# A change to a kernel

A Trainium2 kernel in raw Bass. Each change is traced through the code before it is run; then its result is given, and at the end why.

## The inputs

From the reference program:

~~~python
D_MODEL = 1024
BATCH = 1
SEQ = 512
DEPTH = 2
DEC_BATCH = 8
DEC_SEQ = 1
PAST_LEN = 4096
PAGE_SIZE = 128
MLA_HEADS = 8
Q_RANK = 384
KV_RANK = 256
NOPE_DIM = 64
ROPE_DIM = 32
V_DIM = 64
MLA_WIDTH = MLA_HEADS * V_DIM
ROPE_THETA = 10000.0
Q_BLOCK = 128
GMLP_GROUPS = 8
GMLP_CHUNK = 128
GMLP_WIDTH = 512
GMLP_GDIM = GMLP_WIDTH // GMLP_GROUPS
GLA_HEADS = 4
GLA_DK = 64
GLA_DV = 128
GLA_KW = GLA_HEADS * GLA_DK
GLA_VW = GLA_HEADS * GLA_DV
GLA_GATE_RANK = 16
GLA_TAU = 16.0
GLA_CHUNK = 64
N_BRANCH = 3
D_FF = ((8 * D_MODEL // 3 + 255) // 256) * 256
IN_SPLITS = (Q_RANK, KV_RANK, ROPE_DIM, GMLP_WIDTH, GMLP_WIDTH, GLA_KW, GLA_KW, GLA_VW,
             GLA_GATE_RANK, GLA_VW, N_BRANCH * D_MODEL)
D_IN = sum(IN_SPLITS)
kernel_name = 'hybrid_mla_gmlp_gla_decoder_step'
~~~

The reference program's inputs, by name, type and shape:

~~~text
x_prompt: float32 [1, 512, 1024]
x_sample: float32 [8, 1, 1024]
cache_ckv: float32 [2, 320, 128, 256]
cache_krope: float32 [2, 320, 128, 32]
state_gla: float32 [2, 8, 4, 64, 128]
page_table: int32 [8, 32]
g_mix: float32 [2, 1024]
w_in: float32 [2, 1024, 6320]
g_q: float32 [2, 384]
w_uq: float32 [2, 384, 8, 96]
g_kv: float32 [2, 256]
w_uk: float32 [2, 256, 8, 64]
w_uv: float32 [2, 256, 8, 64]
g_v: float32 [2, 512]
b_v: float32 [2, 512]
w_s: float32 [2, 8, 128, 128]
b_s: float32 [2, 8, 128]
w_a2: float32 [2, 16, 256]
b_a: float32 [2, 256]
g_gla: float32 [2, 128]
w_pa: float32 [2, 512, 1024]
w_pb: float32 [2, 512, 1024]
w_pc: float32 [2, 512, 1024]
w_o: float32 [2, 1024, 1024]
g_ffn: float32 [2, 1024]
w_gu: float32 [2, 1024, 5632]
w_down: float32 [2, 2816, 1024]
g_final: float32 [1024]
~~~

## The kernel

This version passes the check below. Parts that the changes do not touch are left out, as marked.

~~~python
import numpy as np
from contextlib import ExitStack
import concourse.bass as bass
from concourse import mybir
F32, F32R, BF16, I32 = mybir.dt.float32, mybir.dt.float32r, mybir.dt.bfloat16, mybir.dt.int32
ALU, ACT, AX = mybir.AluOpType, mybir.ActivationFunctionType, mybir.AxisListType
D, TP, TS, DEPTH, DEC = 1024, 512, 8, 2, 8
T, HT = TP + TS, (TP + TS) // 2
KD = D // 128
PAGE, NPG = 128, 32
H, QR, KVR, NOPE, ROPE = 8, 384, 256, 64, 32
GW, GH, GV = 512, 4, 128
# ... lines 13 to 16 left out
SC = float((NOPE + ROPE) ** -0.5)
NEG = -1e30
LEVELS = [64, 32, 16, 8, 4, 2, 1]
POFF = {3: 0, 0: 512, 2: 640, 1: 1024}
# ... lines 21 to 28 stand in the diff
PROMPT_FILLERS = ("v3", "u0", "u1", "u2", "u3")
def constants():
    pos = np.concatenate([np.arange(TP), np.full(TS, NPG * PAGE)]).astype(np.float32)
    inv = np.power(np.float32(10000.0), -np.arange(16, dtype=np.float32) * np.float32(2.0) / np.float32(32.0)).astype(np.float32)
    ang = (pos[None, :] * inv[:, None]).astype(np.float32)
    cos, sin = np.cos(ang), np.sin(ang)
    cos2, sin2 = np.concatenate([cos, cos]), np.concatenate([-sin, sin])
    one = np.ones((64, T), np.float32)
    rot = np.concatenate([one, cos2, sin2, cos2, sin2, one, cos2, cos2, cos2, cos2, sin2, sin2, sin2, sin2])
    rot = rot.reshape(4, 128, T).transpose(1, 0, 2).reshape(128, 4 * T)
    i = np.arange(128)
    ident = np.eye(128)
    neg = np.where(i[None, :] <= i[:, None], 0.0, NEG)
# ... lines 42 to 52 stand in the diff
        g = p % 32 // 8
        if g < 2:
# ... lines 55 to 61 stand in the diff
    per_layer = [v[n].reshape(DEPTH, -1, 128) for n in names]
    last = np.stack([v["g_final"].reshape(-1, 128)] * DEPTH)
    return np.ascontiguousarray(np.concatenate(per_layer + [last], axis=1).transpose(0, 2, 1))
def spatial_rows(v):
    bias = v["b_s"].reshape(DEPTH, 4, 2, 128).transpose(0, 2, 1, 3).reshape(DEPTH, 2, 512)
    first = v["w_s"][:, :, 0, 0].reshape(DEPTH, 4, 2).transpose(0, 2, 1)
    return np.ascontiguousarray(np.repeat(np.concatenate([bias, first], axis=2), 64, axis=1))
# ... lines 69 to 117 left out
def laid_out(v):
    v = {n: (x.reshape(DEPTH, x.shape[1], -1) if n in ("w_uq", "w_uk", "w_uv") else x) for n, x in v.items()}
    out = constants()
    out["gains"] = gain_columns(v)
    out["spatial"] = spatial_rows(v)
    out["x_t"] = np.ascontiguousarray(np.concatenate([v["x_prompt"][0], v["x_sample"][:, 0]]).T
# ... lines 124 to 134 stand in the diff
    out["page_order"] = np.ascontiguousarray(table.reshape(1, -1))
    for n in ("state_gla", "w_uv", "w_a2"):
        out[n] = v[n]
# ... lines 138 to 150 left out
    def mark(self, key, event=None, by=1):
        sem = self.sem(key)
        self.count[key] += by
        self.last = (key, self.count[key])
        if event is not None:
            assert (self.layer, event) not in self.at, event
            self.at[self.layer, event] = self.last
        return sem, by
    def same(self, event, other):
        self.at[self.layer, event] = self.at[self.layer, other]
    def upto(self, event):
        if not self.known:
            return self.sem("x_loaded"), 16
        key, value = self.known[self.layer, event] if (self.layer, event) in self.known else self.known[-1, event]
        return self.sem(key), value
# ... lines 166 to 168 left out
def plan():
    groups, slabs, narrow = ["n1"], [], set()
# ... lines 171 to 191 left out
    for h in range(8):
        if h < 7:
            scores(h + 1)
        if h:
            groups.append(f"o{h - 1}")
        groups.append(f"pt{h}a")
        if h < 5:
# ... lines 199 to 206 stand in the diff
        if h + 3 < 8:
            lin(f"q{h + 3}")
    groups.extend(["bv", "Sn", "o7"])
    wide = len(groups)
# ... lines 211 to 257 left out
    for m in range(8):
        groups.append(f"dn{m}")
        if m == 1:
            groups.append("nx")
# ... lines 262 to 268 stand in the diff
        return {"v": [3, 4], "u": [3, 4], "q": [6, 7], "k": [2], "o": [5]}.get(g[0])
    if len(g) == 3 and g[0] == "s" and g[1].isdigit():
# ... lines 271 to 274 left out
def places(groups, narrow):
    at, before, held, turn = {}, {}, {}, 0
    for g in groups:
# ... lines 278 to 291 left out
        elif g in narrow:
            banks = [2 * (turn % 3), 2 * (turn % 3) + 1][:1 if g[:2] == "mx" else 2]
            turn = (turn % 3 + 1) % 3
        else:
            banks = [2 * turn, 2 * turn + 1]
            turn = (turn + 1) % 4
        at[g] = banks[0]
        before[g] = sorted({held[b] for b in banks if b in held}, key=groups.index)
# ... lines 300 to 316 left out
def trunk(nc, a, known):
    groups, slabs, narrow = plan()
    first_bank, before = places(groups, narrow)
    si = {n: i for i, (n, _) in enumerate(slabs)}
    stack = ExitStack()
    with stack:
        S = Signals(nc, stack, known)
        mark, upto, own = S.mark, S.upto, S.own
        cursor = [(nc.sbuf_base + 31) // 32 * 32]
        top = [0]
        def sb(name, shape, dt=F32):
            size = int(np.prod(shape[1:])) * mybir.dt.size(dt)
            t = nc.alloc_sbuf_tensor_at(name, shape, dt, offset=cursor[0])
            cursor[0] += (size + 31) // 32 * 32
            top[0] = max(top[0], cursor[0])
            return t
# ... lines 333 to 337 left out
        cursor[0] = raw_at
# ... lines 339 to 343 left out
        ones, ident = sb("ones", [128, 128]), sb("ident", [128, 128])
        identb, negb = sb("identb", [128, 128], BF16), sb("negb", [128, 128], BF16)
# ... lines 346 to 352 stand in the diff
        cursor[0] = x_at
        brh[1], brl[1] = sb("hbh", [128, 4, T], F32R), sb("hbl", [128, 4, T], F32R)
        cursor[0] = x_at
        brh[0], brl[0] = sb("hah", [128, 4, T], F32R), sb("hal", [128, 4, T], F32R)
        cursor[0] = fixed
        oah, oal = sb("oah", [128, 4, TP], F32R), sb("oal", [128, 4, TP], F32R)
        mix_at = fixed + 16640
        cursor[0] = mix_at
        macc = sb("macc", [128, KD, T])
        after_acc = cursor[0]
        cursor[0] = mix_at
        ckvf, krot = sb("ckvf", [128, 2, T]), sb("krot", [128, T])
# ... lines 365 to 369 left out
        assert cursor[0] <= after_acc
        cursor[0] = after_acc
        smp, qsf = sb("smp", [8, 288]), sb("qsf", [128, H, TS])
        sample_at = cursor[0]
        rotk = sb("rotk", [128, 2, T])
# ... lines 375 to 390 stand in the diff
        nmx = [sb(f"nmx{i}", [128, 4]) for i in range(2)]
        rsum = [sb(f"rsum{i}", [128, 4]) for i in range(2)]
        rrec = [sb(f"rrec{i}", [128, 4]) for i in range(2)]
# ... lines 394 to 400 stand in the diff
        cursor[0] = tail_at
        wsT = sb("wsT", [128, 8, 128])
        bsb, w00 = sb("bsb", [128, 4, 128]), sb("w00", [128, 4])
# ... lines 404 to 423 stand in the diff
        pTn = sb("pTn", [8, 128])
# ... lines 425 to 431 stand in the diff
        assert cursor[0] <= tail_at, (cursor[0], tail_at)
        cursor[0] = fixed
# ... lines 434 to 436 left out
        assert cursor[0] <= mix_at
        cursor[0] = after_acc
# ... lines 439 to 444 left out
        cursor[0] = late
        Vsel = sb("Vsel", [8, 2, DEC, 128])
        AT, atmp = sb("AT", [128, 2, 4, 128]), sb("atmp", [128, 2, 4, 128])
        cursor[0] -= 4096
        S0 = sb("S0", [128, DEC, 128])
        S1 = sb("S1", [128, DEC, 128])
        Vt, kbt = sb("Vt", [128, 4, 2, 128]), sb("kbt", [128, 4, 128])
# ... lines 452 to 457 stand in the diff
        mh = sb("mh", [128, KD, T], F32R)
        cursor[0] = after_c
        ml = sb("ml", [128, KD, T], F32R)
        cursor[0] = fixed
# ... lines 462 to 465 left out
        def bank(g, b=0):
            return PS[:, first_bank[g] + b, :]
# ... lines 468 to 479 left out
        def wait_slab_used(eng, who, i):
            name, last = slabs[i]
            is_last = i + 1 >= len(slabs) or slabs[i + 1][1] != last
            eng.wait_ge(*upto(f"pe {last}" if is_last else f"read {name}"))
        def load_slab(act, i, l):
            last = S.last
            n = slab_columns(slabs[i][0])
            act.dma_start(raw[i % RAW_RING][:, 0:n], a["wpack"][bass.ds(l, 1), :, slab_at[i]:slab_at[i] + n].rearrange("a p m -> p (a m)")).then_inc(*mark(f"raw_loaded{i % RAW_RING}", f"raw {i}", 16))
# ... lines 488 to 495 left out
        def _(dve):
# ... lines 497 to 530 left out
            def normed(n, src, gain, dh, dl, prefix, place=None):
                pend = []
                for k in range(n):
# ... lines 534 to 538 left out
                    dve.scalar_tensor_tensor(y, src(k), gn[:, gain + k:gain + k + 1], rs[:, :], ALU.mult, ALU.mult).then_inc(*mark("value_ready", f"y {prefix}{k}"))
                    pend.append((k, y))
                    if len(pend) == 2:
                        kk, yy = pend.pop(0)
# ... lines 543 to 545 left out
            def evac(g, dst, src, e=None):
                dve.wait_ge(*upto(f"pe {g}"))
                dve.tensor_copy(dst, src).then_inc(*mark("dve_evac", e or f"free {g}"))
# ... lines 549 to 554 left out
            dve.wait_ge(*upto("ld ident"))
# ... lines 556 to 559 left out
            dve.tensor_scalar(ptab[:, :], ptab[:, :], 0, pool_pages - 1, ALU.max, ALU.min).then_inc(*mark("setup_step", "pages clamped"))
            dve.wait_ge(*upto("ld neg"))
# ... lines 562 to 565 left out
            for l in range(DEPTH):
                S.enter(l)
                split[0] = 0
                dve.wait_ge(*upto("ld gains"))
# ... lines 570 to 578 left out
                dve.wait_ge(*upto("ld rot"))
                dve.wait_ge(*upto("pe krA"))
                dve.tensor_tensor(halves(krt[:, :]), pair("krA"), halves(rotk[:, 0, :]), ALU.mult).then_inc(*mark("dve_evac", "free krA"))
                weights(si["krB"])
                dve.wait_ge(*upto("pe krB"))
                dve.tensor_tensor(halves(krot[:, :]), pair("krB"), halves(rotk[:, 1, :]), ALU.mult).then_inc(*mark("dve_evac", "free krB"))
# ... lines 585 to 587 left out
                dve.tensor_tensor(krot[:, :], krt[:, :], krot[:, :], ALU.add).then_inc(*mark("value_ready", "krot"))
# ... lines 589 to 596 left out
                for i, g in enumerate(("v01", "v23")):
                    lo(g, [(vl[:, 2 * i:2 * i + 2, :], pair(g, 512), vh[:, 2 * i:2 * i + 2, :])])
                dve.wait_ge(*upto("pe smpT"))
                dve.wait_ge(*own())
# ... lines 601 to 606 stand in the diff
                    dve.wait_ge(*upto(f"pe q{h}"))
                    y = ynext()
                    dve.tensor_tensor(halves(y[:, :]), pair(f"q{h}"), halves(rot[:, e, :]), ALU.mult).then_inc(*mark("value_ready", f"y q{h}"))
                    dve.wait_ge(*upto(f"y q{h}"))
                    dve.wait_ge(*own())
                    dve.tensor_copy(qsf[:, h, :], y[:, TP:T]).then_inc(*mark("dve_evac", f"qs {h}"))
                    lo(f"q{h}", [(qxl[e][:, :], y[:, :], qxh[e][:, :])])
                def keys(j):
# ... lines 615 to 650 left out
                def centred():
                    dve.wait_ge(*upto("pe bm"))
                    dve.wait_ge(*upto("act vf"))
                    for i in range(4):
                        ins = dve.scalar_tensor_tensor(halves(vf[:, i, :]), pair("bm"), -1.0 / GW, halves(vf[:, i, :]),
                                                       ALU.mult, ALU.add)
                        ins.then_inc(*mark("value_ready", f"vc {i}" if i < 3 else "free bm"))
                def latent_queries():
                    dve.wait_ge(*upto("pe q7"))
                    dve.wait_ge(*upto("pe k3"))
                    dve.memset(qlz[:, :, :, :], 0.0).then_inc(*mark("dve_step"))
# ... lines 662 to 672 stand in the diff
                queries(1)
                keys(0)
# ... lines 675 to 679 left out
                for h in range(8):
# ... lines 681 to 688 left out
                        weights(si[PROMPT_FILLERS[h]])
                    elif h == 5:
# ... lines 691 to 698 stand in the diff
                    if h + 3 < 8:
                        queries(h + 3)
                dve.wait_ge(*upto("ld ws"))
                dve.tensor_tensor(wsT[:, :, :], wsT[:, :, :], tri[:, :].unsqueeze(1).broadcast_to([128, 8, 128]), ALU.mult).then_inc(*mark("value_ready", "wsT"))
                rsqrt("bv", GW, 1e-5)
                dve.wait_ge(*upto("pe Sn"))
                dve.tensor_tensor(sn8[:, :], bank("Sn")[:, 0:8], newm[:, 0:8], ALU.add).then_inc(*mark("dve_evac", "free Sn"))
# ... lines 706 to 714 left out
                def key_maximum(n):
                    dve.wait_ge(*upto(f"free K{n}"))
                    dve.tensor_reduce(mxs[:, n:n + 1], scs[:, 512 * n:512 * n + 512], AX.X, ALU.max).then_inc(*mark("dve_evac", f"max K{n}"))
                def spatial():
                    dve.wait_ge(*upto("act uf"))
                    pend = []
                    for i in range(4):
# ... lines 722 to 726 left out
                        dve.tensor_tensor(y[:, 0:TP].rearrange("p (c t) -> p c t", c=4),
                                          bank(f"mx{i}").rearrange("p (c t) -> p c t", c=4),
                                          bsb[:, i, :].unsqueeze(1).broadcast_to([128, 4, 128]), ALU.add).then_inc(*mark("dve_evac", f"free mx{i}"))
# ... lines 730 to 749 left out
                dve.tensor_reduce(mxs[:, 8:9], sn8[:, :], AX.X, ALU.max).then_inc(*mark("dve_step"))
# ... lines 751 to 755 left out
                def merged(j, m):
                    dve.wait_ge(*upto(f"sig {j}{m}"))
                    dve.wait_ge(*upto(f"pe P{j}{m}"))
                    if j == 1:
                        dve.tensor_tensor(halves(macc[:, m, :]), pair(f"P1{m}"), halves(gsig[m % 2][:, :]), ALU.mult).then_inc(*mark("dve_evac", f"free P1{m}"))
                        return
                    dve.wait_ge(*own())
                    dve.tensor_tensor(halves(gtmp[:, :]), pair(f"P{j}{m}"), halves(gsig[m % 2][:, :]), ALU.mult).then_inc(*mark("dve_evac", f"free P{j}{m}"))
# ... lines 764 to 769 left out
                for c in range(8):
                    if c < 7:
                        if c:
                            dve.wait_ge(*upto(f"read V{8 * c - 1}"))
# ... lines 774 to 783 left out
                dve.tensor_scalar(rec[:, 2:4], newm[:, 8:10], rec[:, 1:2], None, ALU.mult).then_inc(*mark("dve_step"))
# ... lines 785 to 788 left out
                dve.scalar_tensor_tensor(Oacc[:, :], bank("O")[:, 256:512], rec[:, 3:4], Oacc[:, :], ALU.mult, ALU.add).then_inc(*mark("dve_evac", "free O"))
                def sample_output():
                    dve.wait_ge(*upto("pe oh"))
                    src = bank("oh")[:, 0:64].rearrange("p (m e b) -> p e m b", e=2, b=8)
# ... lines 793 to 795 left out
                    ins.then_inc(*mark("dve_evac", "free oh"))
                    dve.wait_ge(*upto("ha back"))
                    lo("ysm", [(brl[0][:, :, TP:T], ysm[:, :, :], brh[0][:, :, TP:T])])
                for p in range(2):
                    dve.wait_ge(*upto(f"pe a{p}"))
                    dve.tensor_scalar(halves(bA[:, :]), pair(f"a{p}"), gn[:, B_A + p:B_A + p + 1], 0.0, ALU.add, ALU.min).then_inc(*mark("value_ready", f"zmin {p}"))
# ... lines 802 to 807 left out
                    dve.tensor_tensor(bA[:, :], bA[:, :], rs0[:, :], ALU.subtract).then_inc(*mark("dve_step"))
# ... lines 809 to 831 left out
                    dve.tensor_copy(Vt[:, :, :, :].rearrange("p (a c) v w -> p a (c v w)", a=2), pair(f"Vt{p}", 512)).then_inc(*mark("dve_evac", f"free Vt{p}"))
                    dve.wait_ge(*upto(f"free gq{p}"))
                    dve.wait_ge(*upto(f"free gk{p}"))
                    def masked_in(n):
                        dve.wait_ge(*upto(f"pe A{p}{n}"))
                        m = lev[:, n, :].unsqueeze(1).broadcast_to([128, 4, 128])
                        for e in range(2):
                            src = bank(f"A{p}{n}", e).rearrange("p (c t) -> p c t", c=4)
# ... lines 840 to 847 left out
                    def exponents(n):
                        L = LEVELS[n]
                        bv = b[:, 0:TP].rearrange("p (n two t) -> p n two t", two=2, t=L)
# ... lines 851 to 874 left out
                    bv = b[:, 0:TP].rearrange("p (c t) -> p c t", c=4)
# ... lines 876 to 902 left out
                    dve.tensor_copy(kvs[:, :, :].rearrange("p a b -> p (a b)"), bank(f"Ks{p}")[0:8, 0:384]).then_inc(*mark("dve_evac", f"free Ks{p}"))
# ... lines 904 to 945 left out
                    dve.tensor_tensor(halves(xT[:, m, :]), pair(f"wo{m}"), halves(xT[:, m, :]), ALU.add).then_inc(*mark("dve_evac", f"free wo{m}"))
# ... lines 947 to 966 left out
                    dve.tensor_tensor(halves(xT[:, m, :]), pair(f"dn{m}"), halves(xT[:, m, :]), ALU.add).then_inc(*mark("dve_evac", f"free dn{m}"))
# ... lines 968 to 983 left out
        def _(act):
# ... lines 985 to 1034 left out
            for l in range(DEPTH):
# ... lines 1036 to 1069 left out
                def exps(h):
# ... lines 1071 to 1074 left out
                    for n, i in enumerate((3, 0, 2, 1)):
                        w = 128 * (i + 1)
                        src = {3: bank(f"s{h}a"), 0: bank(f"s{h}a", 1)[:, 0:128], 2: bank(f"s{h}a", 1)[:, 128:512],
# ... lines 1078 to 1271 left out
        def _(pe):
# ... lines 1273 to 1275 left out
            def begin(g):
                assert groups[done_groups[0]] == g, (g, groups[done_groups[0]])
                for held in before[g]:
                    pe.wait_ge(*upto(last_read(held)))
                done_groups[0] += 1
# ... lines 1281 to 1284 left out
            def linear(g, parts, xh, xl, c0=0, full=T, ready=None):
# ... lines 1286 to 1288 left out
                for n in parts:
# ... lines 1290 to 1301 left out
                    if n != parts[-1]:
                        ins.then_inc(*mark("slab_read", f"read {n}"))
                ins.then_inc(*mark("group_ready", f"pe {g}"))
            nsq = [0]
            def add_square(g, first, last):
# ... lines 1307 to 1311 left out
                if last:
                    ins.then_inc(*mark("group_ready", f"pe {g}"))
# ... lines 1314 to 1320 left out
            def turn(out, in_):
                n = in_.shape[0]
                return pe.transpose(out, in_, ident[0:n, 0:n])
            pe.wait_ge(*upto("ld ident"))
# ... lines 1325 to 1331 left out
            for l in range(DEPTH):
# ... lines 1333 to 1350 left out
                for i, g in enumerate(("v01", "v23")):
# ... lines 1352 to 1358 left out
                    ins.then_inc(*mark("group_ready", f"pe {g}"))
                begin("smpT")
                pe.wait_ge(*upto("krot"))
                for k in range(2):
                    turn(bank("smpT")[0:8, 128 * k:128 * k + 128], ckvf[:, k, TP:T])
                turn(bank("smpT")[0:8, 256:384], krot[:, TP:T]).then_inc(*mark("group_ready", "pe smpT"))
# ... lines 1365 to 1368 left out
                def scores(h):
# ... lines 1370 to 1374 left out
                    for i, g, b, c in ((3, "a", 0, 0), (0, "a", 1, 0), (2, "a", 1, 128), (1, "b", 0, 0)):
# ... lines 1376 to 1379 left out
                        if i == 2:
                            ins.then_inc(*mark("group_ready", f"pe s{h}a"))
                    ins.then_inc(*mark("group_ready", f"pe s{h}b"))
                def turn_probs(h, half):
                    e = h % 2
                    if half == "a":
# ... lines 1386 to 1391 left out
                        ins.then_inc(*mark("group_ready", f"pe pt{h}a"))
                    else:
# ... lines 1394 to 1397 left out
                        ins.then_inc(*mark("group_ready", f"pe pt{h}b"))
                def pv(h):
# ... lines 1400 to 1403 left out
                    for s in range(4):
                        w = 512 - 128 * s
                        x = [PTh[:, TOFF[s]:TOFF[s] + w], PTl[:, TOFF[s]:TOFF[s] + w]]
                        ins = passes(bank(f"o{h}")[:, 128 * s:512], [vh[:, s, m], vl[:, s, m]], x, s, s == 0, s == 3)
                    ins.then_inc(*mark("group_ready", f"pe o{h}"))
                def latent_queries():
                    begin("ql")
# ... lines 1411 to 1432 stand in the diff
                query(0)
                query(1)
                key(0)
# ... lines 1436 to 1438 left out
                pe.wait_ge(*upto("lo krot"))
# ... lines 1440 to 1442 left out
                for h in range(8):
# ... lines 1444 to 1450 left out
                    elif h == 5:
                        begin("bm")
                        pe.wait_ge(*upto("act vf"))
                        for k in range(4):
                            for b in range(2):
                                ins = pe.matmul(bank("bm", b)[:, 0:HT], ones[:, :], vf[:, k, HT * b:HT * b + HT], start=k == 0, stop=k == 3)
# ... lines 1457 to 1464 stand in the diff
                    if h + 3 < 8:
                        query(h + 3)
# ... lines 1467 to 1473 stand in the diff
                            ins = pe.matmul(bank("Sn")[32 * bj:32 * bj + 32, 0:8], qlz[:, kk, 4 * g + bj, :], kn[:, kk, :],
                                            start=(g, kk) == (0, 0), stop=(g, kk) == (1, 2))
                ins.then_inc(*mark("group_ready", "pe Sn"))
                pv(7)
                def keys(col):
                    n = col // 4
                    if col % 4 == 0:
                        begin(f"K{n}")
                    out = bank(f"K{n}")[:, 128 * (col % 4):128 * (col % 4) + 128]
# ... lines 1483 to 1492 stand in the diff
                        ins.then_inc(*mark("group_ready", f"pe K{n}"))
                        S.same(f"read K{2 * col + 1}", f"pe K{n}")
                def turn_scores(c):
                    begin(f"pt{c}n")
# ... lines 1497 to 1499 left out
                    ins.then_inc(*mark("group_ready", f"pe pt{c}n"))
                def values(col):
                    c = col // 4
                    pe.wait_ge(*upto(f"free pt{c}n"))
                    for g in range(2):
# ... lines 1505 to 1510 left out
                        if u < 63:
                            ins.then_inc(*mark("values_read", f"read V{u}"))
                    if col == 31:
                        ins.then_inc(*mark("group_ready", "pe O"))
                def turn_values():
                    for k, g in enumerate(("vt01", "vt23")):
# ... lines 1517 to 1523 left out
                        ins.then_inc(*mark("group_ready", f"pe {g}"))
                def mix_tokens():
                    pe.wait_ge(*upto("wsT"))
                    pe.wait_ge(*upto("free vt23"))
                    for i in range(4):
# ... lines 1529 to 1535 left out
                        ins.then_inc(*mark("group_ready", f"pe mx{i}"))
# ... lines 1537 to 1549 left out
                turn(bank("pn")[0:8, 0:128], sn8[:, :]).then_inc(*mark("group_ready", "pe pn"))
# ... lines 1551 to 1573 left out
                def sample_output():
                    begin("oh")
                    pe.wait_ge(*upto("free Ot"))
                    pe.wait_ge(*upto("ld wuvf"))
# ... lines 1578 to 1582 left out
                    ins.then_inc(*mark("group_ready", "pe oh"))
                for p in range(2):
                    begin(f"a{p}")
                    pe.wait_ge(*upto("free ga"))
                    pe.wait_ge(*upto("ld wa2"))
# ... lines 1588 to 1590 left out
                    ins.then_inc(*mark("group_ready", f"pe a{p}"))
                    gq, gk = gqs[p], gks[p]
                    gate(0, 4 * p)
                    if p == 0:
# ... lines 1595 to 1598 left out
                        ins.then_inc(*mark("group_ready", "pe Ot"))
# ... lines 1600 to 1608 left out
                    ins.then_inc(*mark("group_ready", f"pe Vt{p}"))
                    for n in range(8):
# ... lines 1611 to 1618 left out
                        ins.then_inc(*mark("group_ready", f"pe A{p}{n}"))
# ... lines 1620 to 1627 left out
                    ins.then_inc(*mark("group_ready", f"pe Kt{p}"))
# ... lines 1629 to 1635 left out
                    ins.then_inc(*mark("group_ready", f"pe U{p}"))
# ... lines 1637 to 1647 left out
                    ins.then_inc(*mark("group_ready", f"pe oc{p}"))
# ... lines 1649 to 1652 left out
                    ins.then_inc(*mark("group_ready", f"pe Ks{p}"))
# ... lines 1654 to 1660 left out
                    ins.then_inc(*mark("group_ready", f"pe Us{p}"))
# ... lines 1662 to 1668 left out
                    ins.then_inc(*mark("group_ready", f"pe os{p}"))
# ... lines 1670 to 1696 left out
        def _(sp):
            S.last = None
            S.enter(-1)
# ... lines 1700 to 1711 stand in the diff
                S.enter(l)
                sp.dma_start(gn[:, :], a["gains"][bass.ds(l, 1), :, :].rearrange("a p c -> p (a c)")).then_inc(*mark("gains_loaded", "ld gains", 16))
                sp.dma_start(rot[:, :, :], a["c_rot"][:, 0:2 * T].rearrange("p (a t) -> p a t", a=2)).then_inc(*mark("rot_loaded", None, 16))
                sp.dma_start(rotk[:, :, :], a["c_rot"][:, 2 * T:4 * T].rearrange("p (a t) -> p a t", a=2)).then_inc(*mark("rot_loaded", "ld rot", 16))
                sp.dma_start(a["x_keep"], xT[:, :, :]).then_inc(*mark("x_kept", "x kept", 16))
                sp.dma_start(wsT[:, :, :], a["w_sT"][bass.ds(l, 1), :, :, :].rearrange("a s g t -> s (a g) t")).then_inc(*mark("ws_loaded", None, 16))
                sp.dma_start(bsb[:, :, :], a["spatial"][bass.ds(l, 1), :, 0:512].rearrange("a p (g t) -> p (a g) t", g=4)).then_inc(*mark("ws_loaded", None, 16))
                sp.dma_start(w00[:, :], a["spatial"][bass.ds(l, 1), :, 512:516].rearrange("a p c -> p (a c)")).then_inc(*mark("ws_loaded", "ld ws", 16))
                sp.wait_ge(*upto("y ckvn1"))
                sp.dma_start(a["new_ckv_prompt"][bass.ds(l, 1), :, :, :].rearrange("a p k t -> p (a k) t"), ckvf[:, :, 0:TP]).then_inc(*mark("ckv_stored", "out ckv", 16))
                sp.wait_ge(*upto("krot"))
                sp.dma_start(a["new_krope_prompt"][bass.ds(l, 1), :, :].rearrange("a p t -> p (a t)"), krot[0:32, 0:TP]).then_inc(*mark("kr_stored", "out kr", 16))
                sp.wait_ge(*upto("free smpT"))
                sp.dma_start(a["new_ckv_sample"][bass.ds(l, 1), :, 0, :].rearrange("a b r -> b (a r)"), smp[:, 0:256]).then_inc(*mark("smp_stored", None, 16))
                sp.dma_start(a["new_krope_sample"][bass.ds(l, 1), :, 0, :].rearrange("a b r -> b (a r)"), smp[:, 256:288]).then_inc(*mark("smp_stored", "out smp", 16))
# ... lines 1727 to 1740 stand in the diff
                            sp.dma_start(wuvf[:, :, :], a["w_uv"][bass.ds(l, 1), :, :].rearrange("a (k p) m -> p (a k) m", p=128)).then_inc(*mark("wuvf_loaded", "ld wuvf", 16))
# ... lines 1742 to 1749 stand in the diff
                        sp.dma_start(a["new_gmlp_v_sample"][bass.ds(l, 1), :, :, :].rearrange("a p k b -> p (a k) b"), vf[:, :, TP:T]).then_inc(*mark("vs_stored", "out vs", 16))
                for i in range(16):
# ... lines 1752 to 1758 stand in the diff
                                *mark(f"values_loaded{u % V_SLOTS}", f"values {u}" if bj == 3 else None, 16))
                sp.wait_ge(*upto("pe P17"))
# ... lines 1761 to 1763 left out
                sp.dma_start(wa2[:, :], a["w_a2"][bass.ds(l, 1), :, :].rearrange("a r c -> r (a c)")).then_inc(*mark("wa2_loaded", "ld wa2", 16))
                sp.dma_start(lev[:, :, :], a["c_lev"].rearrange("p (a b) -> p a b", a=8)).then_inc(*mark("lev_loaded", "ld lev", 16))
                for p in range(2):
                    sp.wait_ge(*upto(f"AT {p}7"))
                    sp.dma_start(S0[:, :, :], a["state_gla"][bass.ds(l, 1), :, 2 * p:2 * p + 2, :, :].rearrange("a b h k v -> (a h k) b v")).then_inc(*mark("s0_loaded", f"S0 {p}", 16))
                    sp.wait_ge(*upto(f"free U{p}"))
                    sp.dma_start(a["new_gla_prompt"][bass.ds(l, 1), 0, 2 * p:2 * p + 2, :, :].rearrange("a h k v -> (a h k) v"), Sall[:, 4, :]).then_inc(*mark("gla_stored", f"out Sall {p}", 16))
                    sp.wait_ge(*upto(f"out Sall {p}"))
                    sp.wait_ge(*upto(f"free Us{p}"))
                    sp.dma_start(a["new_gla_sample"][bass.ds(l, 1), :, 2 * p:2 * p + 2, :, :].rearrange("a b h k v -> (a h k) b v"), S1[:, :, :]).then_inc(*mark("gla_s_stored", f"out S1 {p}", 16))
# ... lines 1774 to 1776 left out
                sp.wait_ge(*upto("out smp"))
# ... lines 1778 to 1785 left out
        def _(pool):
            S.enter(-1)
            pool.wait_ge(*upto("pages clamped"))
            for l in range(DEPTH):
# ... lines 1790 to 1793 left out
                for i in range(16):
                    numbers = page_numbers(mybir.EngineType.Pool, 2 * i + 1)
# ... lines 1796 to 1813 stand in the diff
                                *mark(f"values_too_loaded{u % V_SLOTS}", f"values {u}" if bj == 3 else None, 16))
                pool.wait_ge(*upto("values 63"))
# ... lines 1816 to 1818 left out
_INS = ["x_prompt", "x_sample", "cache_ckv", "cache_krope", "state_gla", "page_table", "g_mix", "w_in", "g_q", "w_uq",
# ... lines 1820 to 1840 left out
        for n, shape in _OUTS:
# ... lines 1842 to 1854 left out
~~~

## The check

Each version is built for the chip and then run in the instruction-level simulator with its race detector on. The run must end, and the outputs must be finite and agree with the reference within bounds. A version can fail by a data race, a semaphore race, a deadlock, NaN or inf, wrong values, a read of memory that it has not written, or a refusal by the build. The simulator fills memory that was never written with NaN and refuses most reads of bytes that still belong to an earlier tile. The race detector takes semaphore waits and drains, with what follows from them, as order. Queue order serves between TensorE's matmuls and transposes, except in the row-tile case below; on another engine it does not order a compute instruction's write after an earlier compute instruction's read, whatever the distance. It also counts as data races, when nothing orders them, two engines on one PSUM bank and 32-partition quadrant, reads included; two matmuls from different row tiles of one tiling mode into one bank and quadrant; and two Pool instructions in which different Q7 cores both read or both write the same 16 partitions, the cores being counted from each operand's start partition. A wait on an engine's compute instruction covers its earlier compute instructions. Most reads of SBUF or PSUM bytes last written under another tensor's name are refused, padding included.

## Change 1, to the kernel above

~~~diff
--- before.py
+++ after.py
@@ -21,8 +21,8 @@
 TOFF = {0: 0, 1: 512, 3: 896, 2: 1024}
 G_MIX, G_Q, G_KV, G_V, B_V, B_A, G_GLA, G_FFN, G_FIN = 0, 8, 11, 13, 17, 21, 23, 24, 32
 RAW_RING, W_RING, AHEAD = 5, 3, 2
-K_SLOTS, V_SLOTS = 4, 6
-KK = 96
+K_SLOTS, V_SLOTS = 5, 6
+KCOL = 2 * PAGE + PAGE * ROPE // 128
 KEY_FILLERS = ("ga", "gq0", "gk0", "gv00", "gv01", "gq1", "gk1", "gv10", "gv11", "gg00", "gg01", "gg10", "gg11")
 KEY_COLUMNS = (2, 3, 2, 3, 2, 3, 2, 3, 2, 3, 2, 3, 2)
 KEYS_DONE = {1: 0, 3: 1, 4: 2, 6: 3, 7: 4, 9: 5, 11: 6, 12: 7}
@@ -42,11 +42,11 @@
     tri = (i[:, None] <= i[None, :]).astype(np.float32)
     lev = [((i[:, None] // L + 1 == i[None, :] // L) & (i[None, :] // L % 2 == 1)) for L in LEVELS] + [ident > 0]
     lev = np.stack(lev, 1).reshape(128, -1)
-    fold = np.zeros((128, 2, KK))
+    fold = np.zeros((128, 2, 4, ROPE))
     for d in range(32):
         for half in (0, 32):
-            fold[64 + half + d, 0, 64 + d] = 1.0
-            fold[half + d, 1, 64 + d] = 1.0
+            fold[64 + half + d, 0, :, d] = 1.0
+            fold[half + d, 1, :, d] = 1.0
     new = np.full((128, 8), NEG)
     pick = np.zeros((128, 2))
     for p in range(128):
@@ -55,7 +55,7 @@
             new[p, 4 * g + p // 32] = 0.0
             pick[p, g] = 1.0
     parts = {"rot": rot, "ident": ident, "neg": neg, "tri": tri, "lev": lev,
-             "fold": fold.reshape(128, 2 * KK), "new": np.concatenate([new, pick], 1)}
+             "fold": fold.reshape(128, 256), "new": np.concatenate([new, pick], 1)}
     return {"c_" + k: np.ascontiguousarray(v, np.float32) for k, v in parts.items()}
 def gain_columns(v):
     names = ("g_mix", "g_q", "g_kv", "g_v", "b_v", "b_a", "g_gla", "g_ffn")
@@ -124,11 +124,12 @@
                                       .reshape(KD, 128, T).transpose(1, 0, 2))
     slabs = plan()[1]
     out["wpack"] = np.stack([np.concatenate([host_slab(n, v, l) for n, _ in slabs], axis=1) for l in range(DEPTH)])
-    keys = np.concatenate([v["cache_ckv"], v["cache_krope"]], axis=-1)
-    out["cache_keys"] = np.ascontiguousarray(keys.transpose(0, 1, 3, 2).reshape(DEPTH, -1, 3, KK, PAGE).transpose(0, 1, 3, 2, 4))
+    pages = v["cache_ckv"].shape[1]
+    latent = v["cache_ckv"].reshape(DEPTH, pages, PAGE, 2, 128).transpose(0, 1, 4, 3, 2).reshape(DEPTH, pages, 128, 2 * PAGE)
+    roped = v["cache_krope"].reshape(DEPTH, pages, 4, PAGE // 4, ROPE).transpose(0, 1, 2, 4, 3).reshape(DEPTH, pages, 128, PAGE // 4)
+    out["cache_keys"] = np.ascontiguousarray(np.concatenate([latent, roped], axis=-1))
     out["cache_vals"] = v["cache_ckv"]
-    uk = np.zeros((DEPTH, 4, 128, 3 * KK), np.float32)
-    uk[..., 0:KVR] = v["w_uk"].reshape(DEPTH, KVR, 4, 128).transpose(0, 2, 3, 1)
+    uk = v["w_uk"].reshape(DEPTH, KVR, 4, 128).transpose(0, 2, 3, 1)
     out["w_ukT"] = np.ascontiguousarray(uk.transpose(0, 2, 1, 3).reshape(DEPTH, 128, -1))
     out["w_sT"] = np.ascontiguousarray(v["w_s"].transpose(0, 3, 1, 2))
     table = v["page_table"].reshape(2, 4, 16, 2).transpose(2, 0, 3, 1)
@@ -199,8 +200,6 @@
             lin(PROMPT_FILLERS[h])
         elif h < 7:
             groups.append({5: "bm", 6: "ql"}[h])
-        else:
-            groups.append("kn")
         groups.append(f"pt{h}b")
         if h % 2 == 0 and h < 6:
             key((h + 2) // 2)
@@ -262,7 +261,7 @@
         slabs.extend((f"dn{m}{i}", f"dn{m}") for i in range(3))
     return groups, slabs, narrow
 def prompt_banks(g):
-    fixed = {"q0": [6, 7], "q1": [0, 1], "bm": [3, 4], "bv": [3, 4], "ql": [3, 4], "kn": [2], "Sn": [0]}
+    fixed = {"q0": [6, 7], "q1": [0, 1], "bm": [3, 4], "bv": [3, 4], "ql": [3, 4], "Sn": [0]}
     if g in fixed:
         return fixed[g]
     if len(g) == 2 and g[1].isdigit():
@@ -346,7 +345,7 @@
         gn = sb("gn", [128, 40])
         one1 = sb("one1", [128, 1])
         ptab = sb("ptab", [1, DEC * NPG], I32)
-        tri, fold, newm = sb("tri", [128, 128]), sb("fold", [128, 2, KK]), sb("newm", [128, 10])
+        tri, newm = sb("tri", [128, 128]), sb("newm", [128, 10])
         fixed = cursor[0]
         vf, uf = xT[:, 0:4, :], xT[:, 4:8, :]
         brh, brl = {}, {}
@@ -375,16 +374,18 @@
         krt = sb("krt", [128, T])
         cursor[0] -= 6240
         P1 = sb("P1", [128, 1280])
-        cursor[0] += 6240 - 5120
+        fold = sb("fold", [128, 2, 128])
+        cursor[0] += 6240 - 5120 - 1024
         queries_at = cursor[0]
         cqh, cql = sb("cqh", [128, 3, T], F32R), sb("cql", [128, 3, T], F32R)
         ckvh, ckvl = sb("ckvh", [128, 2, T], F32R), sb("ckvl", [128, 2, T], F32R)
         after_queries = cursor[0]
-        vh, vl = sb("vh", [128, 4, 512], F32R), sb("vl", [128, 4, 512], F32R)
         kxh = [sb(f"kxh{e}", [128, TP], F32R) for e in range(2)]
         kxl = [sb(f"kxl{e}", [128, TP], F32R) for e in range(2)]
         qxh = [sb(f"qxh{e}", [128, T], F32R) for e in range(2)]
         qxl = [sb(f"qxl{e}", [128, T], F32R) for e in range(2)]
+        after_heads = cursor[0]
+        vh, vl = sb("vh", [128, 4, 512], F32R), sb("vl", [128, 4, 512], F32R)
         PTh = sb("PTh", [128, 1280], F32R)
         PTl = sb("PTl", [128, 1280], F32R)
         mx = [sb(f"mx{i}", [128, 4]) for i in range(2)]
@@ -394,7 +395,7 @@
         P = [P0, P1]
         tail_at = cursor[0]
         cursor[0] = mix_at
-        wukT = sb("wukT", [128, 4, 3, KK])
+        wukT = sb("wukT", [128, 4, 2, 128])
         cursor[0] = mix_at + 6240
         vtok = sb("vtok", [128, 4, 512])
         assert cursor[0] <= after_acc
@@ -404,20 +405,19 @@
         cursor[0] = tail_at
         gsig = [sb(f"gsig{i}", [128, T]) for i in range(2)]
         gtmp = sb("gtmp", [128, T])
-        sn8, kn = sb("sn8", [128, DEC]), sb("kn", [KK, 3, DEC])
+        sn8, kn = sb("sn8", [128, DEC]), sb("kn", [128, 3, DEC])
         cursor[0] = sample_at
         wuvf = sb("wuvf", [128, 2, 512])
         Oacc, OT = sb("Oacc", [128, KVR]), sb("OT", [128, 2, 128])
         assert cursor[0] <= queries_at
         cursor[0] = queries_at
-        qlz = sb("qlz", [KK, 3, DEC, 32])
+        qlz = sb("qlz", [128, 6, DEC, 32])
         ring_at = cursor[0]
-        kpg = [sb(f"kpg{i}", [KK, 4, 3, 128]) for i in range(K_SLOTS)]
-        after_ring = cursor[0]
-        assert ring_at + 2 * 6144 <= after_queries
+        kpg = [sb(f"kpg{i}", [128, 4, KCOL]) for i in range(K_SLOTS)]
+        assert ring_at + 3 * 4 * 4 * KCOL <= after_queries and cursor[0] <= after_heads
         cursor[0] = ring_at
         vpg = [sb(f"vpg{i}", [128, 4, KVR]) for i in range(V_SLOTS)]
-        assert cursor[0] <= after_ring
+        after_ring = cursor[0]
         cursor[0] = after_ring
         scs = sb("scs", [128, NPG * PAGE])
         pT = [sb(f"pT{i}", [128, 4, 128]) for i in range(2)]
@@ -425,7 +425,6 @@
         ysm = sb("ysm", [128, 4, TS])
         sgs = [sb(f"sg{i}", [128, 2, T]) for i in range(2)]
         ga = sb("ga", [16, T])
-        bA, bB = sb("bA", [128, T]), sb("bB", [128, TP])
         efs, ebl = sb("efs", [128, TS]), sb("ebl", [128, 4])
         mxs, lc = sb("mxs", [128, 9]), sb("lc", [128, 9])
         nms, rec = sb("nms", [128, 2]), sb("rec", [128, 4])
@@ -452,6 +451,7 @@
         qb = sb("qb", [128, TP])
         Sall = sb("Sall", [128, 5, 128])
         kvs, wa2 = sb("kvs", [8, 3, 128]), sb("wa2", [16, 256])
+        bA, bB = sb("bA", [128, T]), sb("bB", [128, TP])
         assert cursor[0] <= after_ring + 16384 + 4096
         ee, qe, ke = [ee, rs0[:, 0:TP]], [qe, var[:, 0:TP]], [ke, rs[:, 0:TP]]
         cursor[0] = mix_at
@@ -601,6 +601,8 @@
                 dve.tensor_copy(smp[0:8, 0:256], bank("smpT")[0:8, 0:256])
                 dve.wait_ge(*own())
                 dve.tensor_copy(smp[0:8, 256:288], bank("smpT")[0:8, 256 + 64:256 + 96]).then_inc(*mark("dve_evac", "free smpT"))
+                dve.tensor_copy(kn[:, 0:2, :], ckvf[:, :, TP:T])
+                dve.tensor_copy(kn[:, 2, :], krot[:, TP:T]).then_inc(*mark("dve_evac", "kn"))
                 def queries(h):
                     e = h % 2
                     weights(si[f"q{h}"])
@@ -662,11 +664,11 @@
                     dve.wait_ge(*own())
                     dve.wait_ge(*upto("pe ql"))
                     for e in range(2):
-                        for kk in range(4):
-                            r, of = (slice(64, KK), 1 - e) if kk == 3 else (slice(0, 64 if kk == 2 else KK), e)
-                            src = bank("ql", of)[r, 32 * kk:32 * kk + 32].rearrange("p (m b) -> p b m", m=4)
+                        for kk in range(6):
+                            r, of = (slice(0, 128), e) if kk < 2 else (slice(32 * (kk - 2), 32 * (kk - 2) + 32), 1 - e)
+                            src = bank("ql", of)[r, 32 * min(kk, 2):32 * min(kk, 2) + 32].rearrange("p (m b) -> p b m", m=4)
                             for g in range(2):
-                                ins = dve.tensor_copy(qlz[r, min(kk, 2), 4 * g:4 * g + 4, 8 * g + e:8 * g + 8:2], src[:, 4 * g:4 * g + 4, :])
+                                ins = dve.tensor_copy(qlz[r, kk, 4 * g:4 * g + 4, 8 * g + e:8 * g + 8:2], src[:, 4 * g:4 * g + 4, :])
                     ins.then_inc(*mark("dve_evac", "free ql"))
                 weights(si["v0"])
                 queries(0)
@@ -691,8 +693,6 @@
                         centred()
                     elif h == 6:
                         latent_queries()
-                    else:
-                        evac("kn", kn[:, :, :].rearrange("p k b -> p (k b)"), bank("kn")[0:KK, 0:24])
                     turned(h, "b")
                     if h % 2 == 0 and h < 6:
                         keys((h + 2) // 2)
@@ -1411,22 +1411,16 @@
                     pe.wait_ge(*upto("ld wukT"))
                     pe.wait_ge(*upto("qs 7"))
                     for m in range(4):
-                        for kk in range(3):
+                        for kk in range(2):
                             for e in range(2):
                                 r = slice(64 * e, 64 * e + 64)
-                                out = bank("ql", e)[0:KK, 32 * kk + 8 * m:32 * kk + 8 * m + 8]
+                                out = bank("ql", e)[:, 32 * kk + 8 * m:32 * kk + 8 * m + 8]
                                 ins = pe.matmul(out, wukT[r, m, kk, :], qsf[r, 2 * m + e, :], start=True, stop=True)
                         for e in range(2):
                             r = slice(64 - 64 * e, 128 - 64 * e)
-                            out = bank("ql", 1 - e)[0:KK, 96 + 8 * m:96 + 8 * m + 8]
+                            out = bank("ql", 1 - e)[:, 64 + 8 * m:64 + 8 * m + 8]
                             ins = pe.matmul(out, fold[r, e, :], qsf[r, 2 * m + e, :], start=True, stop=True)
                     ins.then_inc(*mark("group_ready", "pe ql"))
-                def new_keys():
-                    begin("kn")
-                    pe.wait_ge(*upto("free smpT"))
-                    for kk in range(3):
-                        ins = turn(bank("kn")[0:KK, 8 * kk:8 * kk + 8], smp[:, KK * kk:KK * kk + KK])
-                    ins.then_inc(*mark("group_ready", "pe kn"))
                 def branch_b(name):
                     linear(name, [name], hh, hl)
                 branch_b("v0")
@@ -1457,8 +1451,6 @@
                         ins.then_inc(*mark("group_ready", "pe bm"))
                     elif h == 6:
                         latent_queries()
-                    else:
-                        new_keys()
                     turn_probs(h, "b")
                     if h % 2 == 0 and h < 6:
                         key((h + 2) // 2)
@@ -1467,7 +1459,7 @@
                 sums("bv", 4)
                 begin("Sn")
                 pe.wait_ge(*upto("free ql"))
-                pe.wait_ge(*upto("free kn"))
+                pe.wait_ge(*upto("kn"))
                 for g in range(2):
                     for kk in range(3):
                         for bj in range(4):
@@ -1483,10 +1475,14 @@
                     for g in range(2):
                         u = 2 * col + g
                         pe.wait_ge(*upto(f"keys {u}"))
-                        for kk in range(3):
+                        for kk in range(2):
                             for bj in range(4):
-                                ins = pe.matmul(out[32 * bj:32 * bj + 32, :], qlz[:, kk, 4 * g + bj, :], kpg[u % K_SLOTS][:, bj, kk, :],
-                                                start=(g, kk) == (0, 0), stop=(g, kk) == (1, 2))
+                                ins = pe.matmul(out[32 * bj:32 * bj + 32, :], qlz[:, kk, 4 * g + bj, :],
+                                                kpg[u % K_SLOTS][:, bj, PAGE * kk:PAGE * kk + PAGE], start=(g, kk) == (0, 0), stop=False)
+                        for t in range(4):
+                            for bj in range(4):
+                                ins = pe.matmul(out[32 * bj:32 * bj + 32, 32 * t:32 * t + 32], qlz[:, 2 + t, 4 * g + bj, :],
+                                                kpg[u % K_SLOTS][:, bj, 2 * PAGE:KCOL], start=False, stop=(g, t) == (1, 3))
                         if u % 8 < 7:
                             ins.then_inc(*mark("keys_read", f"read K{u}"))
                     if col % 4 == 3:
@@ -1700,12 +1696,11 @@
             sp.dma_start(ident[:, :], a["c_ident"]).then_inc(*mark("ident_loaded", "ld ident", 16))
             sp.dma_start(sq[0][:, 0:128], a["c_neg"]).then_inc(*mark("neg_loaded", "ld neg", 16))
             sp.dma_start(xT[:, :, :], a["x_t"]).then_inc(*mark("x_loaded", "x in", 16))
-            sp.dma_start(tri[:, :], a["c_tri"]).then_inc(*mark("fold_loaded", None, 16))
-            sp.dma_start(fold[:, :, :], a["c_fold"].rearrange("p (a b) -> p a b", a=2)).then_inc(*mark("fold_loaded", None, 16))
-            sp.dma_start(newm[:, :], a["c_new"]).then_inc(*mark("fold_loaded", "ld fold", 16))
+            sp.dma_start(tri[:, :], a["c_tri"]).then_inc(*mark("new_loaded", None, 16))
+            sp.dma_start(newm[:, :], a["c_new"]).then_inc(*mark("new_loaded", "ld new", 16))
             sp.dma_start(ptab[:, :], a["page_order"]).then_inc(*mark("ptab_loaded", "ptab", 16))
             sp.wait_ge(*upto("pages clamped"))
-            sp.wait_ge(*upto("ld fold"))
+            sp.wait_ge(*upto("ld new"))
             sp.wait_ge(*upto("pe first sum"))
             S.last = None
             for l in range(DEPTH):
@@ -1727,14 +1722,18 @@
                 sp.wait_ge(*upto("out ckv"))
                 sp.wait_ge(*upto("out kr"))
                 sp.wait_ge(*upto("lo krot"))
-                sp.dma_start(wukT[:, :, :, :], a["w_ukT"][bass.ds(l, 1), :, :].rearrange("a p (m k c) -> p (a m) k c", k=3, m=4)).then_inc(*mark("wuk_loaded", "ld wukT", 16))
+                sp.wait_ge(*upto("kn"))
+                sp.dma_start(wukT[:, :, :, :], a["w_ukT"][bass.ds(l, 1), :, :].rearrange("a p (m k c) -> p (a m) k c", k=2, m=4)).then_inc(*mark("wuk_loaded", None, 16))
+                sp.dma_start(fold[:, :, :], a["c_fold"].rearrange("p (a b) -> p a b", a=2)).then_inc(*mark("wuk_loaded", "ld wukT", 16))
                 sp.wait_ge(*upto("pe q7"))
                 sp.wait_ge(*upto("pe k3"))
                 for i in range(16):
                     numbers = page_numbers(mybir.EngineType.SP, 2 * i)
                     for q in range(2):
                         u = 4 * i + 2 * q
-                        if u == 2:
+                        if u == 4:
+                            sp.wait_ge(*upto("pe s7b"))
+                        if u == 6:
                             sp.wait_ge(*upto("lo o7"))
                             sp.dma_start(a["ha_high"], oah[:, :, :].bitcast(F32)).then_inc(*mark("ha_kept", None, 16))
                             sp.dma_start(a["ha_low"], oal[:, :, :].bitcast(F32)).then_inc(*mark("ha_kept", "ha kept", 16))
@@ -1742,8 +1741,8 @@
                         if u >= K_SLOTS:
                             sp.wait_ge(*upto(f"read K{u - K_SLOTS}"))
                         for bj in range(4):
-                            sp.dma_start(kpg[u % K_SLOTS][:, bj, :, :],
-                                         a["cache_keys"][bass.ds(l, 1), bass.ds(numbers[4 * q + bj], 1), :, :, :].rearrange("a n p k s -> p (a n k) s")).then_inc(
+                            sp.dma_start(kpg[u % K_SLOTS][:, bj, :],
+                                         a["cache_keys"][bass.ds(l, 1), bass.ds(numbers[4 * q + bj], 1), :, :].rearrange("a n p c -> p (a n c)")).then_inc(
                                 *mark(f"keys_loaded{u % K_SLOTS}", f"keys {u}" if bj == 3 else None, 16))
                     if i == 5:
                         sp.wait_ge(*upto("vn"))
@@ -1752,7 +1751,7 @@
                     numbers = page_numbers(mybir.EngineType.SP, 2 * i)
                     for q in range(2):
                         u = 4 * i + 2 * q
-                        sp.wait_ge(*upto({0: "read K60", 2: "read K61", 4: "read K63"}[u] if u < V_SLOTS else f"read V{u - V_SLOTS}"))
+                        sp.wait_ge(*upto({0: "read K60", 2: "read K62", 4: "read K63"}[u] if u < V_SLOTS else f"read V{u - V_SLOTS}"))
                         for bj in range(4):
                             sp.dma_start(vpg[u % V_SLOTS][:, bj, :],
                                          a["cache_vals"][bass.ds(l, 1), bass.ds(numbers[4 * q + bj], 1), :, :].rearrange("a n p r -> p (a n r)")).then_inc(
@@ -1796,18 +1795,18 @@
                     for q in range(2):
                         u = 4 * i + 2 * q + 1
                         if u == 3:
-                            pool.wait_ge(*upto("pe o7"))
+                            pool.wait_ge(*upto("pe s7b"))
                         if u >= K_SLOTS:
                             pool.wait_ge(*upto(f"read K{u - K_SLOTS}"))
                         for bj in range(4):
-                            pool.dma_start(kpg[u % K_SLOTS][:, bj, :, :],
-                                           a["cache_keys"][bass.ds(l, 1), bass.ds(numbers[4 * q + bj], 1), :, :, :].rearrange("a n p k s -> p (a n k) s")).then_inc(
+                            pool.dma_start(kpg[u % K_SLOTS][:, bj, :],
+                                           a["cache_keys"][bass.ds(l, 1), bass.ds(numbers[4 * q + bj], 1), :, :].rearrange("a n p c -> p (a n c)")).then_inc(
                                 *mark(f"keys_too_loaded{u % K_SLOTS}", f"keys {u}" if bj == 3 else None, 16))
                 for i in range(16):
                     numbers = page_numbers(mybir.EngineType.Pool, 2 * i + 1)
                     for q in range(2):
                         u = 4 * i + 2 * q + 1
-                        pool.wait_ge(*upto({1: "read K61", 3: "read K62", 5: "read K63"}[u] if u < V_SLOTS else f"read V{u - V_SLOTS}"))
+                        pool.wait_ge(*upto({1: "read K61", 3: "read K63", 5: "read K63"}[u] if u < V_SLOTS else f"read V{u - V_SLOTS}"))
                         for bj in range(4):
                             pool.dma_start(vpg[u % V_SLOTS][:, bj, :],
                                            a["cache_vals"][bass.ds(l, 1), bass.ds(numbers[4 * q + bj], 1), :, :].rearrange("a n p r -> p (a n r)")).then_inc(
~~~

### Trace

1. Hunks in order.
   - Constants: `K_SLOTS` 4→5, `KCOL` = 256+32 = 288, `KK` gone.
   - `constants`: `fold` becomes 128×256.
   - `laid_out`: `cache_keys` packs 288 columns per page; `w_ukT` has 256 per head pair.
   - `plan`/`prompt_banks`: group `kn` (bank 2) goes.
   - Allocation: `fold` moves behind `P1`; `kx*`/`qx*` swap with `vh`/`vl`; `wukT`, `kn`, `qlz` and `kpg` are reshaped; `bA`, `bB` move to the late block.
   - DVE: two copies make `kn`; `latent_queries` spreads over six blocks; the `kn` evacuation goes.
   - PE: `ql` writes 128 partitions, `new_keys` goes, `Sn` waits for `kn`, `keys` gets 32-column matmuls.
   - SP and Pool: `fold_loaded` becomes `new_loaded`, `fold` loads per layer, key and value waits change.

2. Host layouts. `latent` puts latent dim 128kk+r at row r, column 128kk+s. `roped` puts token 32t+j, rope dim d, at row 32t+d, column 256+j. `uk` is (DEPTH,4,128,256), then 128×(4·2·128), matching `wukT[r, m, kk, :]`. `fold[64+half+d, 0, :, d]` copies each rope sum into rows 32t+d for all four t. The formulas agree with the device indices used below. The declarations of the DRAM inputs are left out.

3. Layout, in bytes from `queries_at`.
   - `cqh`, `cql`, `ckvh`, `ckvl` take 12480+8320 = 20800. `kxh` runs to 24896, `kxl` to 28992, `qxh` to 33152, `qxl` to 37312 (`after_heads`); `vh`, `vl` run to 53696, and `PTh` starts there as before.
   - `qlz` is 6·8·32·4 = 6144, so `ring_at` = 6144. A key slot is 4608: 6144+13824 = 19968 ≤ 20800, and 6144+23040 = 29184 ≤ 37312. Both asserts hold.
   - The value slots take 24576, so `after_ring` = 30720, against 27648 before. `scs` ends at 47104 and `pT` at 51200.
   - The block up to `tail_at` grows by 3072 and loses `bA`+`bB` = 4128, so it shrinks by 1056.

4. Does the late block still meet `cursor[0] <= after_ring + 16384 + 4096`? The limit rises 3072 and the content 4128, so 1056 bytes of former slack are needed. From `late`: 12288 with `Vsel` and `AT`, 20480 with `S0`, `S1`, 26624 with `Vt`, `kbt`, 33792 with `qb`, `Sall`, `kvs`, `wa2`, then 37920. The limit is `after_acc`+7648+51200 = `after_acc`+58848, so `late` may be up to `after_acc`+20928. The lines that set `late` are left out, so this stays open.

5. New place of `bA`. The first printed write follows `pe a0`. PE issues `a0` after the value matmuls and `pe O`, so `scs` and `pT` beneath have been consumed. The block ends no later than `pTn`, so `sgs` and `ga` are clear.

6. `fold` address. From `sample_at`: `rotk` 0–4160, `krt` 4160–6240, `P1` 0–5120, `fold` 5120–6144, and the final +96 restores 6240. Is `krt` still read when the DMA lands? SP has passed `krot`, the mark of the add that reads `krt`, and now `kn`. `OT` sits at 5120–6144 too, but is written only after the key and value work, past `pe ql`. Each layer reloads `fold` before use. Its DMA and `wukT`'s share `wuk_loaded`; `ld wukT` is the full count of both, 32 in layer 0, which the Trainium skill's page on DMA requires before data is taken as landed.

7. `wukT` lies over `ckvf` (4096 of 4160 bytes). The new DVE reader of `ckvf` is covered by `sp.wait_ge(*upto("kn"))`. The DVE reaches `kn` without needing `wukT`, so no cycle appears.

8. `kn` copies. They read `ckvf` and `krot`, written by DVE itself; does anything order that? DVE has waited for `pe smpT`, and PE waited for `krot` before it, a DVE mark covering earlier DVE work. The two copies write disjoint parts and the second carries the mark. `kn` is at `tail_at`+6272, past `w00` (ending 6176), so the early write does not meet the `wsT` loads. `krot` fills 128 rows; only rows 0–31 meet nonzero `qlz` in block 2.

9. `ql` row tiles. For e=0, `wukT` rows 0–63 go to bank 0 and `fold` rows 64–127 to bank 1. For e=1, `wukT` rows 64–127 go to bank 1 and `fold` rows 0–63 to bank 0. Each bank sees one row tile only. Columns 0–63 and 64–95 are disjoint, and each matmul is a complete sum with `start=True`. That flag clears bits, not data, per the PSUM page of the Trainium skill.

10. Evacuation. kk=0,1 copy 128 rows from bank e; kk=2..5 copy rows 32(kk−2)..+32 from bank 1−e, columns 64–95. Starts are 0, 32, 64, 96, equal on both sides. Destination `8g+e : 8g+8 : 2` is four columns, source 4×4. The memset zeroes every other row first, with an `own()` wait between. It waits for `pe q7`, the last reader of `cqh` beneath, and for `pe k3`.

11. `keys`, col 0: g=0, kk=0 starts on 128 columns of each 32-partition block; kk=1 adds; t=0..3 add to columns 32t..32t+31, whose bits are set; g=1 adds all again. Token 32t+j meets only rows 32t..+31 of block 2+t, the rest being zero. Suspicion: stop falls only on t=3, columns 96–127. The skill's PSUM page says `last_mm` has no observable effect, so t=0..2 keep full sums. The next col's start clears bits in the bank but leaves finished data, and it uses other columns.

12. Key ring. Slots 0–2 lie in the query operands, behind `pe q7` and `pe k3` on SP (Pool's opening wait is left out). Slot 3 covers 19968–24576 (`ckvl` tail, `kxh`), slot 4 24576–29184 (`kxh1`, `kxl`, 192 bytes of `qxh0`). u=3 on Pool and u=4 on SP wait for `pe s7b`, the last score matmuls. `vh` is no longer touched, so dropping `pe o7` is sound.
   With five slots, slot 0 takes u=0 (SP), 5 (Pool), 10 (SP). SP's u=10 waits for `read K5`, after PE's wait for `keys 5`, so the writes are ordered. SP and Pool count on separate semaphores per slot. Last trip: u=63 uses slot 3 after `read K58`, its previous occupant.

13. Value slots, offsets from `ring_at`: 0 is in key slot 0 (K60); 1 spans 0 and 1 (K61); 2 spans 1 and 2 (K62); 3 spans 2 and 3 (K63); 4 spans 3 and 4 (K63); 5 spans slot 4's tail (K59; the code waits for K63). The waits cover each span.

14. `scs` and `pT` now lie over `qx*`, `vh` and `vl`. They are filled after `pe K0`, and PE issues `pv(7)` before the keys. `sgs` and `ga` shift by 3072 over `vl`, `PTh`, `PTl`; as outputs of key-stage fillers they too follow `pe o7`.

15. Cycles. SP at u=4 waits for `pe s7b`, at u=6 for `lo o7`; neither needs a key page, and both precede u=6's `read K1`. The `ha` store and `wuvf` load still start without any `read K`. Groups and PE calls both drop `kn` at h=7, so `begin`'s assertion keeps step; `free kn` has no printed waiter left.

16. Weighing. No fault is found in printed lines. The riskiest new access is the DMA into key slots 3 and 4 over `kxh`/`kxl`, closed by the `pe s7b` waits. What remains is the unprinted size before `late` (a build refusal) and unprinted users of moved buffers. The forecast is a pass.

Verdict before the run: it passes the check (chance of passing: 83 in 100).

### Result

The version passed the check. It also gave the right result on a Trainium2 chip.

## Why change 1 passed

A near version failed with a data race:

~~~text
RaceCondition: Single-core race (core 0)
WRITE(wukT_123) without proper synchronization with prior op READ(ckvf_88) which is DVE instruction #63, but this WRITE is only synchronized with DVE instructions through #62. The current op is SDMA packets on HWDGE queue of SP (qSPDynamicHW) engines 0,1,2,3,4,5,6,7,8,9,10,11,12,13,14,15 (#17 on engine 0).
Prior Instruction I-341 : DVE TensorCopy out=[dt.float32@kn_132_set:[[24, 128], [1, 16]]] in=[dt.float32@ckvf_88_set+512:[[1040, 128], [520, 2], [1, 8]]] 
[cut]
~~~

From that version to this one:

~~~diff
--- before.py
+++ after.py
@@ -1483,5 +1483,5 @@
                             for bj in range(4):
                                 ins = pe.matmul(out[32 * bj:32 * bj + 32, 32 * t:32 * t + 32], qlz[:, 2 + t, 4 * g + bj, :],
-                                                kpg[u % K_SLOTS][:, bj, 2 * PAGE:KCOL], start=False, stop=g == 1)
+                                                kpg[u % K_SLOTS][:, bj, 2 * PAGE:KCOL], start=False, stop=(g, t) == (1, 3))
                         if u % 8 < 7:
                             ins.then_inc(*mark("keys_read", f"read K{u}"))
@@ -1697,9 +1697,9 @@
             sp.dma_start(sq[0][:, 0:128], a["c_neg"]).then_inc(*mark("neg_loaded", "ld neg", 16))
             sp.dma_start(xT[:, :, :], a["x_t"]).then_inc(*mark("x_loaded", "x in", 16))
-            sp.dma_start(tri[:, :], a["c_tri"]).then_inc(*mark("fold_loaded", None, 16))
-            sp.dma_start(newm[:, :], a["c_new"]).then_inc(*mark("fold_loaded", "ld fold", 16))
+            sp.dma_start(tri[:, :], a["c_tri"]).then_inc(*mark("new_loaded", None, 16))
+            sp.dma_start(newm[:, :], a["c_new"]).then_inc(*mark("new_loaded", "ld new", 16))
             sp.dma_start(ptab[:, :], a["page_order"]).then_inc(*mark("ptab_loaded", "ptab", 16))
             sp.wait_ge(*upto("pages clamped"))
-            sp.wait_ge(*upto("ld fold"))
+            sp.wait_ge(*upto("ld new"))
             sp.wait_ge(*upto("pe first sum"))
             S.last = None
@@ -1723,4 +1723,5 @@
                 sp.wait_ge(*upto("out kr"))
                 sp.wait_ge(*upto("lo krot"))
+                sp.wait_ge(*upto("kn"))
                 sp.dma_start(wukT[:, :, :, :], a["w_ukT"][bass.ds(l, 1), :, :].rearrange("a p (m k c) -> p (a m) k c", k=2, m=4)).then_inc(*mark("wuk_loaded", None, 16))
                 sp.dma_start(fold[:, :, :], a["c_fold"].rearrange("p (a b) -> p a b", a=2)).then_inc(*mark("wuk_loaded", "ld wukT", 16))
~~~

The place most easily broken is the reuse of `ckvf`'s bytes by `wukT`, both placed at `mix_at`. The change adds a late DVE reader, `dve.tensor_copy(kn[:, 0:2, :], ckvf[:, :, TP:T])`, issued after the `free smpT` copy. SP's other waits in the layer before the `wukT` load (`y ckvn1`, `krot`, `free smpT`, `out ckv`, `out kr`, `lo krot`) do not cover that reader. `sp.wait_ge(*upto("kn"))` does: the mark sits on the next DVE copy, and a wait on an engine's compute instruction covers its earlier compute instructions.

The near version lacks that wait. Its message names the pair: the DMA `WRITE(wukT_123)` against `READ(ckvf_88)` by DVE instruction #63, I-341, whose output is `kn_132`; the write was "only synchronized with DVE instructions through #62". `wukT` takes 4·2·128·4 = 4096 bytes per partition of `ckvf`'s 4160. The columns read in the first block lie at bytes 2048–2079, inside that.

The deciding rule comes from the check and the message: a write over another engine's read needs a semaphore order. The skill's overview agrees that engines synchronize only through semaphores. The `stop` and `new_loaded` edits do not bear on this pair. The passing version ran correctly on the chip; no chip run of the near version is shown.

The trace in hindsight. Step 7 decided it: "The new DVE reader of `ckvf` is covered by `sp.wait_ge(*upto("kn"))`". That is the very line the near version lacks.



Step 4 left open the lines that set `late`; the build's acceptance settles that the assert holds. Step 2 left the DRAM declarations open and step 12 Pool's opening wait; the pass settles both for this check. Step 14 rested partly on left-out writers of `scs`, `pT` and the filler outputs. Step 11's reliance on a partial `stop` having no effect on the sums is borne out by the chip result.

To carry over. When a change adds a reader of a buffer whose bytes a later DMA refills under another name, check that the DMA's queue waits on a mark at or after that reader, not only on the older readers' marks.
